# Down-projection sweeps: a denser schedule of seven-product units, with vector and scalar engine work reordered around pairs of them

A Trainium2 kernel in raw Bass, reviewed for correctness before it was run.

## The reference

~~~python
import math
import jax, jax.numpy as jnp
from jax import lax
import numpy as np
D_MODEL = 2048
BATCH = 1
SEQ = 256
DEPTH = 1
CHUNK = 64
EPS = 1e-6
GMLP_BLOCK = 128
GMLP_WIDTH = D_MODEL // 2
GMLP_GROUPS = 8
GMLP_GROUP_DIM = GMLP_WIDTH // GMLP_GROUPS
HEAD_DIM = 64
N_Q_HEADS = 16
N_KV_HEADS = 4
GQA_GROUP = N_Q_HEADS // N_KV_HEADS
WINDOW = 128
WINDOW_CHUNKS = WINDOW // CHUNK
Q_WIDTH = N_Q_HEADS * HEAD_DIM
KV_WIDTH = N_KV_HEADS * HEAD_DIM
N_BUCKETS = 32
MAX_DISTANCE = 128
D_FF = 4 * D_MODEL
CONV_WIDTH = 3
OFF_U = 0
OFF_V = OFF_U + GMLP_WIDTH
OFF_Q = OFF_V + GMLP_WIDTH
OFF_K = OFF_Q + Q_WIDTH
OFF_KV = OFF_K + KV_WIDTH
OFF_GA = OFF_KV + KV_WIDTH
OFF_GB = OFF_GA + D_MODEL
IN_COLS = OFF_GB + D_MODEL
kernel_name = "hybrid_gmlp_swa_sink_block"
def rms_norm(x, g):
    xf = x.astype(jnp.float32)
    y = xf * lax.rsqrt(jnp.mean(xf * xf, axis=-1, keepdims=True) + EPS)
    return (y * g.astype(jnp.float32)).astype(x.dtype)
def layer_norm(x, g, b):
    xf = x.astype(jnp.float32)
    mu = jnp.mean(xf, axis=-1, keepdims=True)
    var = jnp.mean(jnp.square(xf - mu), axis=-1, keepdims=True)
    y = (xf - mu) * lax.rsqrt(var + EPS)
    return (y * g.astype(jnp.float32) + b.astype(jnp.float32)).astype(x.dtype)
def t5_bucket(rel):
    nb = N_BUCKETS // 2
    ret = (rel > 0).astype(jnp.int32) * nb
    n = jnp.abs(rel)
    max_exact = nb // 2
    nf = jnp.maximum(n, 1).astype(jnp.float32)
    large = max_exact + (jnp.log(nf / max_exact) / math.log(MAX_DISTANCE / max_exact)
                         * (nb - max_exact)).astype(jnp.int32)
    large = jnp.minimum(large, nb - 1)
    return ret + jnp.where(n < max_exact, n, large)
def gmlp_branch(u, v, ln_v_g, ln_v_b, w_spatial, b_spatial):
    b, s, _ = v.shape
    v = layer_norm(v, ln_v_g, ln_v_b)
    vb = v.reshape(b, s // GMLP_BLOCK, GMLP_BLOCK, GMLP_GROUPS, GMLP_GROUP_DIM)
    pos = jnp.arange(GMLP_BLOCK)
    mask = (pos[None, :] // CHUNK) <= (pos[:, None] // CHUNK)
    ws = jnp.where(mask[None], w_spatial, jnp.zeros((), w_spatial.dtype))
    sp = jnp.einsum('gij,bnjgc->bnigc', ws, vb) + b_spatial.T[None, None, :, :, None]
    return u * sp.reshape(b, s, GMLP_WIDTH)
def swa_branch(q, k, v, rel_bias, sinks):
    b, s, _ = q.shape
    nc = s // CHUNK
    kw = WINDOW_CHUNKS * CHUNK
    qc = q.reshape(b, nc, CHUNK, N_KV_HEADS, GQA_GROUP, HEAD_DIM)
    pad = (WINDOW_CHUNKS - 1) * CHUNK
    def band(t):
        tp = jnp.pad(t, ((0, 0), (pad, 0), (0, 0)))
        tp = tp.reshape(b, nc + WINDOW_CHUNKS - 1, CHUNK, N_KV_HEADS, HEAD_DIM)
        parts = [tp[:, w:w + nc] for w in range(WINDOW_CHUNKS)]
        return jnp.concatenate(parts, axis=2)
    kb, vb = band(k), band(v)
    scores = jnp.einsum('bcqhgd,bckhd->bchgqk', qc, kb).astype(jnp.float32) / math.sqrt(HEAD_DIM)
    qi = jnp.arange(CHUNK)[:, None]
    kj = jnp.arange(kw)[None, :]
    rel = kj - pad - qi
    bias = rel_bias.astype(jnp.float32)[t5_bucket(rel)]
    bias = jnp.transpose(bias, (2, 0, 1)).reshape(N_KV_HEADS, GQA_GROUP, CHUNK, kw)
    scores = scores + bias[None, None]
    key_pos = jnp.arange(nc)[:, None] * CHUNK + jnp.arange(kw)[None, :] - pad
    valid = (key_pos >= 0)[None, :, None, None, None, :]
    scores = jnp.where(valid, scores, jnp.float32(-1e30))
    sink = sinks.astype(jnp.float32).reshape(N_KV_HEADS, GQA_GROUP)[None, None, :, :, None, None]
    m = jnp.maximum(jnp.max(scores, axis=-1, keepdims=True), sink)
    p = jnp.exp(scores - m)
    probs = p / (jnp.sum(p, axis=-1, keepdims=True) + jnp.exp(sink - m))
    out = jnp.einsum('bchgqk,bckhd->bcqhgd', probs.astype(v.dtype), vb)
    return out.reshape(b, s, Q_WIDTH)
def conv_ffn(h, w_up, conv_w, w_down):
    s = h.shape[1]
    up = h @ w_up
    upp = jnp.pad(up, ((0, 0), (CONV_WIDTH - 1, 0), (0, 0)))
    conv = sum(upp[:, i:i + s] * conv_w[i] for i in range(CONV_WIDTH))
    gate, val = conv[..., :D_FF], conv[..., D_FF:]
    return (jax.nn.gelu(gate, approximate=True) * val) @ w_down
def setup_inputs(seed: int = 0) -> dict:
    key = jax.random.key(seed)
    ks = jax.random.split(key, 20)
    f32 = jnp.float32
    nrm = lambda k, shp, sc: jax.random.normal(k, shp, f32) * sc
    return {
        "x": nrm(ks[0], (BATCH, SEQ, D_MODEL), 1.0),
        "ln_pre_mix": 1.0 + nrm(ks[1], (D_MODEL,), 0.05),
        "w_in": nrm(ks[2], (D_MODEL, IN_COLS), D_MODEL ** -0.5),
        "ln_v_g": 1.0 + nrm(ks[3], (GMLP_WIDTH,), 0.05),
        "ln_v_b": nrm(ks[4], (GMLP_WIDTH,), 0.02),
        "w_spatial": nrm(ks[5], (GMLP_GROUPS, GMLP_BLOCK, GMLP_BLOCK), GMLP_BLOCK ** -0.5),
        "b_spatial": 1.0 + nrm(ks[6], (GMLP_GROUPS, GMLP_BLOCK), 0.1),
        "rel_bias": nrm(ks[7], (N_BUCKETS, N_Q_HEADS), 0.2),
        "sinks": nrm(ks[8], (N_Q_HEADS,), 0.5),
        "w_a_out": nrm(ks[9], (GMLP_WIDTH, D_MODEL), GMLP_WIDTH ** -0.5),
        "w_b_out": nrm(ks[10], (Q_WIDTH, D_MODEL), Q_WIDTH ** -0.5),
        "w_o": nrm(ks[11], (D_MODEL, D_MODEL), D_MODEL ** -0.5),
        "ln_post_mix": 1.0 + nrm(ks[12], (D_MODEL,), 0.05),
        "ln_pre_ffn": 1.0 + nrm(ks[13], (D_MODEL,), 0.05),
        "w_up": nrm(ks[14], (D_MODEL, 2 * D_FF), D_MODEL ** -0.5),
        "conv_w": nrm(ks[15], (CONV_WIDTH, 2 * D_FF), CONV_WIDTH ** -0.5),
        "w_down": nrm(ks[16], (D_FF, D_MODEL), D_FF ** -0.5),
        "ln_post_ffn": 1.0 + nrm(ks[17], (D_MODEL,), 0.05),
    }
def reference(x, ln_pre_mix, w_in, ln_v_g, ln_v_b, w_spatial, b_spatial, rel_bias, sinks,
              w_a_out, w_b_out, w_o, ln_post_mix, ln_pre_ffn, w_up, conv_w, w_down,
              ln_post_ffn):
    for _ in range(DEPTH):
        h = rms_norm(x, ln_pre_mix)
        proj = h @ w_in
        z = jax.nn.gelu(proj[..., OFF_U:OFF_Q], approximate=True)
        u, v_sg = z[..., :GMLP_WIDTH], z[..., GMLP_WIDTH:]
        q = proj[..., OFF_Q:OFF_K]
        k = proj[..., OFF_K:OFF_KV]
        v = proj[..., OFF_KV:OFF_GA]
        gate_a = jax.nn.sigmoid(proj[..., OFF_GA:OFF_GB])
        gate_b = jax.nn.sigmoid(proj[..., OFF_GB:])
        y_a = gmlp_branch(u, v_sg, ln_v_g, ln_v_b, w_spatial, b_spatial) @ w_a_out
        y_b = swa_branch(q, k, v, rel_bias, sinks) @ w_b_out
        mix = (gate_a * y_a + gate_b * y_b) @ w_o
        x = x + rms_norm(mix, ln_post_mix)
        h2 = rms_norm(x, ln_pre_ffn)
        x = x + rms_norm(conv_ffn(h2, w_up, conv_w, w_down), ln_post_ffn)
    return x
_drawn_inputs = setup_inputs
def setup_inputs(seed=0):
    import zlib
    import numpy as np
    out = dict(_drawn_inputs(seed))
    spreads = {}
    factors = {'ln_v_b': 5.617, 'sinks': 8.0}
    for name, (base, spread) in spreads.items():
        noise = np.random.default_rng([zlib.crc32(name.encode()), seed]).standard_normal(out[name].shape)
        drawn = base * np.exp(spread * noise) if base else spread * noise
        out[name] = __import__('jax').numpy.asarray(drawn.astype(out[name].dtype))
    for name, factor in factors.items():
        out[name] = (out[name] * factor).astype(out[name].dtype)
    return out
~~~

## The kernel before

This version passed the check below.

Parts that the change does not touch are left out, as marked.

~~~python
import math
from contextlib import ExitStack
import concourse.bass as bass
from concourse import mybir
ALU = mybir.AluOpType
ACT = mybir.ActivationFunctionType
AX = mybir.AxisListType
F32 = mybir.dt.float32
F32R = mybir.dt.float32r
P = 128
S = 256
T = S // P
D = 2048
KD = D // P
GW = 1024
G8 = GW // P
CHUNK = 64
HD = 64
HQ = 16
HKV = 4
REP = HQ // HKV
QW = HQ * HD
KVW = HKV * HD
BUCKETS = 32
FF = 4 * D
EPS = 1e-6
OFF_V = GW
OFF_Q = 2 * GW
OFF_GA = OFF_Q + QW + 2 * KVW
REL = 192
UNIT = 2048
HALF = UNIT // 2
RAW = 4
RING = 4
GC = 256
SW = 1024
STORED = FF // GC - 2
FIRST = (3, 2)
DOWN_SEVENS = ((3, 5, 6, 8, 10, 11, 13, 15, 16, 18, 20, 21, 23, 25, 26, 28),
               (2, 4, 5, 7, 9, 10, 12, 14, 15, 17, 19, 20, 22, 24, 25, 27))
N_VSG = 0
N_QKV = N_VSG + KD
N_U = N_QKV + 2 * 2 * (QW + 2 * KVW) // GC
N_GATE = N_U + 2 * 2 * GW // GC
N_Y = N_GATE + 2 * 2 * 2 * D // GC
N_WO = N_Y + 2 * 2 * D // GC
N_UP = N_WO + 2 * KD
N_DOWN = N_UP + 2 * 2 * 2 * FF // GC
N_END = N_DOWN + 2 * FF // P
G_QKV = 0
G_U = G_QKV + (QW + 2 * KVW) // GC
G_GATE = G_U + GW // GC
G_Y = G_GATE + 2 * D // GC
G_UP = G_Y + 2 * D // GC
G_END = G_UP + 2 * FF // GC
XPIECES = ((0, 1), (1, 2), (2, 3), (3, 4), (4, 6), (6, 8), (8, 16))
def block_program(nc, x, x_t, pre_gains, w_in, ln_v_g, ln_v_b, w_spatial, b_spatial, rel_bias, sinks, w_a_out, w_b_out,
                  w_o, ln_post_mix, w_up, conv_w, w_down, ln_post_ffn, bucket_onehot, out):
    x = x.rearrange("b s d -> (b s) d")
    out = out.rearrange("b s d -> (b s) d")
    bias_rows = nc.dram_tensor("bias_rows", (CHUNK, HQ * REL), F32, kind="Internal").ap()
    token_forms = nc.dram_tensor("token_forms", (STORED, P, 12 * P), F32, kind="Internal").ap()
# ... lines 63 to 65 left out
    with ExitStack() as ctx:
        def sb(name, shape, dt=F32):
            return ctx.enter_context(nc.sbuf_tensor(name, shape, dt))
        def sem(name):
            return ctx.enter_context(nc.semaphore(name))
# ... lines 71 to 155 left out
        def given(unit):
            return unit.sweep.src[:, unit.k:unit.k + 2, :].rearrange("p k s -> p (k s)")[:, P:4 * P]
        def two(v):
            return v.rearrange("p (b c) -> p b c", b=2)
        def quarters(block):
            return block.rearrange("p (a b c) -> p a b c", a=2, b=2)
        def part_of_actT(k):
            return actT[:, k:k + 2, :, :].rearrange("p k a s -> p (k a s)")
        EARLY = 2
        early_hi = [part_of_actT(8 + 4 * h) for h in range(EARLY)]
        early_lo = [part_of_actT(10 + 4 * h) for h in range(EARLY)]
        ps = ctx.enter_context(nc.psum_tensor("ps", [P, 8, 512], F32))
# ... lines 168 to 256 left out
        MIX_IN, LNV, MIX_OUT, FFN_IN, FFN_OUT = 0, 2, 4, 6, 8
        SWEEP_MIX, SWEEP_FFN = 10, 14
        ZSUM, ZNEG = 18, 20
        LAST_SQ, LAST_SUM = (22, 23), (24, 25)
        WARM, WARM_OUT = 28, 29
        ROOT, RECIP = 32, 64
        MAX, TOP, SHIFT, SINKEXP, SUM, DEN, RDEN = range(7)
        ATT = (10, 9)
        SHIFTED = (6, 5)
        XC = 512
        WARM_PASSES = 9
        SUMS, HALVES_HI = 7, 5
        class Sweep:
            def __init__(self, index, start, units, sevens, src, sums, s123, s4, p_bank, behind=None, block_sums=None):
                self.index, self.start, self.units, self.sevens = index, start, units, sevens
                self.src, self.sums, self.s123, self.s4, self.p_bank = src, sums, s123, s4, p_bank
# ... lines 273 to 281 left out
        WO_SEVENS = (3, 5)
# ... lines 283 to 285 left out
        FORMS = (0, len(WO_SEVENS), len(WO_SEVENS) + len(DOWN_SEVENS[0]))
        class Unit:
            def __init__(self, sweep, u):
                self.sweep = sweep
                self.k = 2 * u
                self.before = sweep.start + 2 * u
                self.slot = u % RAW
                self.landed = 16 * (self.before // 2 // RAW + 1)
                sevens = [x for x in sweep.sevens if x < u]
                self.forms = FORMS[sweep.index] + len(sevens)
                self.place = sweep.place + 2 * (u - len(sevens))
                self.freed = sweep.start + 2 * (sevens[-1] + 1 if sevens else 0)
                self.seven = u in sweep.sevens
                self.first = u == sweep.sevens[0]
                self.last = u == sweep.sevens[-1]
                self.early_sums = self.first or self.seven and u - 2 not in sweep.sevens
            def free_at(self, j):
                place = self.place + j
                return self.sweep.done[place - RING] if place >= RING else self.sweep.ring_start + place - RING + 1
        WO_SUMS, WO_HALVES, DOWN_SUMS, DOWN_HI, DOWN_LO = SUMS * FORMS[1], HALVES_HI * FORMS[1], 3, 4, 3
        class DownUnit(Unit):
            def __init__(self, sweep, u):
                super().__init__(sweep, u)
                self.stored = sweep.stored <= u < STORED
                n = self.forms - FORMS[1]
                self.summed, self.hi, self.lo = WO_SUMS + DOWN_SUMS * n, WO_HALVES + DOWN_HI * n, WO_HALVES + DOWN_LO * n
                self.turn, self.part, self.part_landed = n, n % 2, 16 * (n // 2 + 1)
                used = [w.start + 2 * v + 2 for w in (down0, down1) for v in w.sevens]
                self.part_free = used[n - 2] if n > 1 else N_DOWN
                self.last_seven_done = used[n - 1] if n else N_DOWN
                self.pair = self.place % RING // 2
                before = [Unit(w, v) for w in (down0, down1)[:sweep.index] for v in range(w.stored, STORED)
                          if v not in w.sevens and (w is not sweep or v < u)]
                self.x_lo_at = 16 * (1 + sum(v.place % RING // 2 == self.pair for v in before))
        CONV = 6
        YS = 3
        def head_at(i):
            return i // REP * REP + i % 2 * 2 + i % REP // 2
        def att_base(kv, n):
            return kv * sum(ATT) + n * ATT[0]
        block = ctx.enter_context(nc.Block())
        @block.sync
        def _(sp):
            def load(m, slot, src):
                if not (isinstance(m, int) and m == 0):
                    sp.wait_ge(lo_ready, 8 * m + (2 * slot - 6))
                dst = raw[:, slot, :].rearrange("p (k c) -> p k c", k=src.shape[1])
                sp.dma_start(dst, src).then_inc(raw_landed[slot], 16)
            def load_x(i):
                k0, k1 = XPIECES[i]
# ... lines 336 to 347 left out
            for c, landed in enumerate((second_half_landed, raw_landed[0])):
                sp.dma_start(raw[:, 0, HALF + c * 512:HALF + (c + 1) * 512],
                             w_in[:, 1, OFF_V + c * 512:OFF_V + (c + 1) * 512]).then_inc(landed, 16)
            for k, landed in ((2, third_half_landed), (3, raw_landed[1])):
                load_x(k)
                sp.dma_start(raw[:, 1, k % 2 * HALF:(k % 2 + 1) * HALF], w_in[:, k, OFF_V:OFF_V + SW]).then_inc(landed, 16)
            for s in (2, 3):
                load_x(s + 2)
# ... lines 356 to 380 left out
            for s in range(RAW):
                sp.wait_ge(lo_ready, N_UP + 2 * s - 6)
                both = w_up[:, 4 * s:4 * s + 4, :].rearrange("p k (g c) -> p g k c", g=2)[:, :, :, 0:GC]
                sp.dma_start(raw[:, s, :].rearrange("p (g k c) -> p g k c", g=2, k=4), both).then_inc(raw_landed[s], 16)
            def store_token_forms(u):
                sp.wait_ge(tokens_lo, u + 1)
# ... lines 387 to 395 left out
            def load_token_forms(unit):
                parts = token_forms[unit.k // 2, :, :]
                if unit.seven:
                    if unit.part_landed > 16:
                        sp.wait_ge(half_used, unit.part_free)
                    sp.dma_start(s_parts[:, unit.part, :].bitcast(F32), parts[:, P:12 * P]).then_inc(s_parts_landed[unit.part], 16)
                else:
                    sp.wait_ge(half_used, unit.free_at(1))
                    sp.dma_start(xs[:, 1, 2 * unit.pair:2 * unit.pair + 2, :].rearrange("p k s -> p (k s)").bitcast(F32),
                                 parts[:, 0:4 * P]).then_inc(x_lo_landed[unit.pair], 16)
            for sweep in (down0, down1):
                for u in range(sweep.units):
                    unit = DownUnit(sweep, u)
                    sp.wait_ge(lo_ready, unit.before - 6)
                    sp.dma_start(raw[:, unit.slot, :].rearrange("p (k c) -> p k c", k=2),
                                 w_down[:, unit.k:unit.k + 2, (sweep.index - 1) * SW:sweep.index * SW])\
                      .then_inc(raw_landed[unit.slot], 16)
                    if sweep is down0 and u == 2:
                        store_token_forms(STORED - 1)
                    if sweep is down0 and u == FIRST[0]:
                        sp.wait_ge(token_forms_stored, 16 * STORED)
                    if sweep.stored <= u - 1 < STORED:
                        load_token_forms(DownUnit(sweep, u - 1))
            sp.wait_ge(lo_ready, down1.sevens_done)
            sp.dma_start(gain2, ln_post_ffn.partition_broadcast(P)).then_inc(small["gain2"], 16)
            pieces = [(0, 0, SW), (0, SW, D)] + [(1, c, c + SW // 2) for c in range(0, D, SW // 2)]
# ... lines 422 to 442 left out
        def _(act):
            def split(m, h, fresh=False, free=None):
                if fresh and h == 2:
                    act.wait_ge(third_half_landed, 16)
                else:
                    act.wait_ge(raw_landed[h // 2], 16 * m + 16)
                if not fresh:
                    act.wait_ge(half_used, 8 * m + (h - RING + 1 if free is None else free))
                act.activation(w_hi[:, h % RING, :], raw[:, h // 2, h % 2 * HALF:(h % 2 + 1) * HALF], ACT.Copy)\
                   .then_inc(hi_ready, 1)
            def split_xs(m, h, src, free=None):
                act.wait_ge(half_used, 8 * m + (h - RING + 1 if free is None else free))
                act.activation(xs[:, 0, h % RING, :], src, ACT.Copy)
                split(m, h, free=free)
            def copy_out(g, bank, used):
                act.wait_ge(half_used, used)
                if not (isinstance(g, int) and g == 0):
                    act.wait_ge(summed, g)
                act.activation(lo_part, ps[:, bank:bank + 2, S:2 * S], ACT.Copy).then_inc(copied, 1)
            def split_x(k):
# ... lines 463 to 465 left out
                act.activation(actT[:, k, 0, :], xT[:, k, :], ACT.Copy, scale=gvec[:, 0, k:k + 1]).then_inc(hi_split, 1)
            def split_rows(which, before, quarter):
                for k in range(4 * quarter, 4 * quarter + 4):
                    act.wait_ge(tr_done, before + k + 1)
                    act.activation(actT[:, k, 0, :], ps[:, 4 + k % 4, 0:S], ACT.Copy, scale=gvec[:, which, k:k + 1])\
                       .then_inc(hi_split, 1)
# ... lines 472 to 620 left out
            def y_turn(i, first=False):
                m = i + N_Y // 8
                g = 4 * i + G_Y
                for h in range(8):
# ... lines 625 to 642 left out
                    if h == (4 if first else 3):
                        if first:
                            act.wait_ge(scaled, G_Y)
                        for off in (0, KD):
                            part = gates[:, bass.ds(4 * i + off, 4), :]
                            act.activation(part, part, ACT.Sigmoid).then_inc(sig_done, 1)
                    if h == 5 and not first:
                        copy_out(g, 0, 8 * m + 2)
# ... lines 651 to 655 left out
            def round_given(unit):
                block = raw[:, unit.slot, :]
                act.wait_ge(raw_landed[unit.slot], unit.landed)
                act.wait_ge(half_used, unit.freed)
                act.activation(b_hi[:, B2:BT], block[:, 2 * BLK:4 * BLK], ACT.Copy).then_inc(form_hi, 1)
                act.activation(b_hi[:, B1:B2], block[:, 0:BLK], ACT.Copy).then_inc(form_hi, 1)
                act.activation(a_hi, given(unit), ACT.Copy).then_inc(form_hi, 1)
            def round_sums(unit):
                n = SUMS * unit.forms
                sums = unit.sweep.sums
                act.wait_ge(form_summed, n + 2)
                act.activation(b_hi[:, BT:BT + 2 * BLK], sums[:, 0, :], ACT.Copy).then_inc(form_hi, 1)
                act.wait_ge(form_summed, n + 6)
                act.activation(s_hi[:, 0:3 * P], unit.sweep.s123, ACT.Copy)
                act.activation(s_hi[:, 3 * P:4 * P], unit.sweep.s4, ACT.Copy).then_inc(form_hi, 1)
                act.wait_ge(form_summed, n + 7)
                act.activation(b_hi[:, BT + 2 * BLK:BT + 4 * BLK], sums[:, 1, :], ACT.Copy).then_inc(hi_ready, 2)
            def b_half(unit, j):
                slot = (unit.place + j) % RING
                act.wait_ge(half_used, unit.free_at(j))
                act.activation(xs[:, 0, slot, :], unit.sweep.src[:, unit.k + j, :], ACT.Copy)
                act.wait_ge(raw_landed[unit.slot], unit.landed)
                act.activation(w_hi[:, slot, :], raw[:, unit.slot, j * HALF:(j + 1) * HALF], ACT.Copy).then_inc(hi_ready, 1)
            def round_given_blocks(unit):
                block = raw[:, unit.slot, :]
                act.wait_ge(raw_landed[unit.slot], unit.landed)
                act.wait_ge(half_used, unit.part_free)
                act.activation(b22_parts[unit.part][0], block[:, 3 * BLK:4 * BLK], ACT.Copy).then_inc(form_hi, 1)
                act.activation(a_parts[:, unit.part, :], given(unit), ACT.Copy).then_inc(form_hi, 1)
                if unit.turn:
                    act.wait_ge(first_products_done, unit.turn)
                act.activation(two(pair_hi), quarters(block)[:, :, 0, :], ACT.Copy).then_inc(form_hi, 1)
            def round_block_sums(unit):
                sums = unit.sweep.block_sums
                act.wait_ge(form_summed, unit.summed + 1)
                if unit.turn:
                    act.wait_ge(middle_products_done, unit.turn)
                act.activation(b_hi[:, BT:BT + 2 * BLK], sums[:, 0, :], ACT.Copy).then_inc(form_hi, 1)
                act.wait_ge(form_summed, unit.summed + 3)
                act.wait_ge(half_used, unit.last_seven_done)
                act.activation(b_hi[:, BT + 2 * BLK:BT + 4 * BLK], sums[:, 1, :], ACT.Copy).then_inc(hi_ready, 2)
            def middle(sweep, behind_first=None):
                for u in sweep.middle:
                    unit = Unit(sweep, u) if sweep is wo_sweep else DownUnit(sweep, u)
                    if unit.seven and sweep is wo_sweep:
                        round_given(unit)
                        round_sums(unit)
                    elif unit.seven:
                        round_given_blocks(unit)
                        round_block_sums(unit)
                        if unit.first and behind_first:
                            behind_first()
                    else:
                        b_half(unit, 0)
                        b_half(unit, 1)
            def copy_p1(sweep):
                act.wait_ge(half_used, sweep.sevens_done)
                act.activation(sweep.sums[:, 1, 0:BLK], ps[:, sweep.p_bank, :], ACT.Copy).then_inc(u_copied, 1)
            act.wait_ge(br_lo, 4)
            for t in range(T):
                act.dma_start(x2[:, t, :], x[t * P:(t + 1) * P, :]).then_inc(x2_landed[t], 16)
            act.dma_start(gain, ln_post_mix.partition_broadcast(P)).then_inc(small["gain"], 16)
            for h in range(2 * WO_SEVENS[0]):
                b_half(Unit(wo_sweep, h // 2), h % 2)
                if h == 1:
                    copy_out(G_UP - 2, 0, N_WO - 2)
                if h == 3:
                    copy_out(G_UP - 1, 2, N_WO)
            act.wait_ge(y_step, YS * D // GC)
            middle(wo_sweep)
            for h in range(wo_sweep.left[0] * 2, KD):
                if h == KD - 1:
                    copy_p1(wo_sweep)
                b_half(Unit(wo_sweep, h // 2), h % 2)
            for i in range(2):
# ... lines 731 to 773 left out
            def round_tokens(it, first):
# ... lines 775 to 779 left out
                act.activation(st_s_hi, token_sums[:], ACT.Copy).then_inc(tokens_hi, 1)
            def up_turn(it, forms=True, first_forms=False):
                m = it + N_UP // 8
                for h in range(8):
# ... lines 784 to 838 left out
        def _(dve):
            def split(m, h, shifted=True):
                dve.wait_ge(hi_ready, 8 * m + (h + 1))
                lo = w_lo_shifted[h % RING] if shifted else w_lo[:, h % RING, :]
                dve.tensor_tensor(lo, raw[:, h // 2, h % 2 * HALF:(h % 2 + 1) * HALF],
                                  w_hi[:, h % RING, :].bitcast(F32), ALU.subtract).then_inc(lo_ready, 1)
            def split_xs(m, h, src):
                dve.wait_ge(hi_ready, 8 * m + (h + 1))
                dve.tensor_tensor(xs[:, 1, h % RING, :], src, xs[:, 0, h % RING, :].bitcast(F32), ALU.subtract)
                split(m, h, shifted=False)
            def add_out(g, bank, dst):
                dve.wait_ge(copied, g + 1)
                dve.tensor_tensor(dst, ps[:, bank:bank + 2, 0:S], lo_part, ALU.add).then_inc(summed, 1)
            def add_scaled(g, bank, dst):
                add_out(g, bank, dst)
                dve.wait_ge(summed, g + 1)
                dve.tensor_tensor(dst, dst, rrow[:].unsqueeze(1).broadcast_to([P, 2, S]), ALU.mult).then_inc(scaled, 1)
            def mean_square(col, width, t, sem, count):
                dve.wait_ge(sem, count)
                c = stat[:, col + t:col + t + 1]
                dve.tensor_scalar(c, c, 1.0 / width, EPS, ALU.mult, ALU.add).then_inc(ms_done, 1)
            def recip(col, t, before):
                dve.wait_ge(rt_done, before + t + 1)
                dve.reciprocal(stat[:, RECIP + col + t:RECIP + col + t + 1], stat[:, ROOT + col + t:ROOT + col + t + 1])\
                   .then_inc(rs_done, 1)
                dve.wait_ge(rs_done, before + t + 1)
            def split_x(k):
                if k < 2:
# ... lines 867 to 992 left out
            def gate_turn(kv, n, first=False):
# ... lines 994 to 1027 left out
                dve.wait_ge(att, at + 2)
                dve.tensor_tensor(sc, sc, spread(TOP), ALU.subtract).then_inc(att, 1)
                dve.tensor_tensor(soft[:, SHIFT, :], sink[:, heads], soft[:, TOP, :], ALU.subtract).then_inc(att, 1)
                split(m, 4)
                split(m, 5)
# ... lines 1033 to 1057 left out
            def branch(g, bank, c, which, is_out=False):
                done = YS * c
                if which == 0:
                    if not is_out:
                        add_out(g, bank, ysum)
                    dve.wait_ge(summed, g + 1)
                    dve.tensor_tensor(yprod, ysum, gates[:, bass.ds(2 * c, 2), :], ALU.mult).then_inc(y_step, 1)
                else:
                    dve.wait_ge(y_step, done + 1)
                    add_out(g, bank, ysum)
                    dve.wait_ge(summed, g + 1)
                    dve.tensor_tensor(ysum, ysum, gates[:, bass.ds(2 * c + KD, 2), :], ALU.mult).then_inc(y_step, 1)
                    dve.wait_ge(y_step, done + 2)
# ... lines 1071 to 1107 left out
            def sum_forms(unit, done):
# ... lines 1109 to 1115 left out
                s1, s2, s3 = (sweep.s123[:, q * P:(q + 1) * P] for q in range(3))
                dve.wait_ge(lo_ready, done)
                dve.wait_ge(raw_landed[unit.slot], unit.landed)
                dve.tensor_tensor(s1, a21, a22, ALU.add).then_inc(form_summed, 1)
                dve.tensor_tensor(t13, quarters(block)[:, :, 1, :], quarters(block)[:, 0, :, :], ALU.subtract).then_inc(form_summed, 1)
                dve.wait_ge(form_summed, n + 1)
                dve.tensor_tensor(s2, s1, a11, ALU.subtract).then_inc(form_summed, 1)
                dve.tensor_tensor(s3, a11, a21, ALU.subtract).then_inc(form_summed, 1)
                dve.wait_ge(form_summed, n + 2)
                dve.tensor_tensor(t2, b22, sweep.sums[:, 0, 0:BLK], ALU.subtract).then_inc(form_summed, 1)
                dve.wait_ge(form_summed, n + 3)
                dve.tensor_tensor(sweep.s4, a12, s2, ALU.subtract).then_inc(form_summed, 1)
                dve.wait_ge(form_summed, n + 5)
                dve.tensor_tensor(t4, b21, t2, ALU.subtract).then_inc(form_summed, 1)
            def sum_blocks(unit, done):
                sums = unit.sweep.block_sums
                block = raw[:, unit.slot, :]
                t2, t4 = sums[:, 1, 0:BLK], sums[:, 1, BLK:2 * BLK]
                b21, b22 = block[:, 2 * BLK:3 * BLK], block[:, 3 * BLK:4 * BLK]
                dve.wait_ge(lo_ready, done)
                dve.wait_ge(raw_landed[unit.slot], unit.landed)
                dve.tensor_tensor(two(sums[:, 0, :]), quarters(block)[:, :, 1, :], quarters(block)[:, 0, :, :], ALU.subtract)\
                   .then_inc(form_summed, 1)
                dve.wait_ge(form_summed, unit.summed + 1)
                dve.tensor_tensor(t2, b22, sums[:, 0, 0:BLK], ALU.subtract).then_inc(form_summed, 1)
                dve.wait_ge(form_summed, unit.summed + 2)
                dve.tensor_tensor(t4, b21, t2, ALU.subtract).then_inc(form_summed, 1)
            def rest(lo, full, hi):
                return dve.tensor_tensor(lo, full, hi.bitcast(F32), ALU.subtract)
            def rest_of_given(unit):
                n = HALVES_HI * unit.forms
                dve.wait_ge(form_hi, n + 1)
                rest(b_lo[:, B2:BT], raw[:, unit.slot, 2 * BLK:4 * BLK], b_hi[:, B2:BT]).then_inc(form_lo, 1)
                dve.wait_ge(form_hi, n + 2)
                rest(b_lo[:, B1:B2], raw[:, unit.slot, 0:BLK], b_hi[:, B1:B2]).then_inc(form_lo, 1)
                dve.wait_ge(form_hi, n + 3)
                rest(a_lo, given(unit), a_hi).then_inc(form_lo, 1)
            def rest_of_sums(unit):
                n = HALVES_HI * unit.forms
                sweep = unit.sweep
                dve.wait_ge(form_hi, n + 4)
                rest(b_lo[:, BT:BT + 2 * BLK], sweep.sums[:, 0, :], b_hi[:, BT:BT + 2 * BLK]).then_inc(form_lo, 1)
                dve.wait_ge(form_hi, n + 5)
                rest(s_lo[:, 0:3 * P], sweep.s123, s_hi[:, 0:3 * P])
                rest(s_lo[:, 3 * P:4 * P], sweep.s4, s_hi[:, 3 * P:4 * P]).then_inc(form_lo, 1)
                dve.wait_ge(hi_ready, unit.before + 2)
                rest(b_lo[:, BT + 2 * BLK:BT + 4 * BLK], sweep.sums[:, 1, :], b_hi[:, BT + 2 * BLK:BT + 4 * BLK])\
                    .then_inc(lo_ready, 2)
            def rest_of_given_blocks(unit):
                block = raw[:, unit.slot, :]
                dve.wait_ge(form_hi, unit.hi + 3)
                rest(two(pair_lo), quarters(block)[:, :, 0, :], two(pair_hi)).then_inc(form_lo, 1)
                rest(b22_parts[unit.part][1], block[:, 3 * BLK:4 * BLK], b22_parts[unit.part][0]).then_inc(form_lo, 1)
            def rest_of_block_sums(unit):
                sums = unit.sweep.block_sums
                dve.wait_ge(form_hi, unit.hi + 4)
                rest(b_lo[:, BT:BT + 2 * BLK], sums[:, 0, :], b_hi[:, BT:BT + 2 * BLK]).then_inc(form_lo, 1)
                dve.wait_ge(hi_ready, unit.before + 2)
                rest(b_lo[:, BT + 2 * BLK:BT + 4 * BLK], sums[:, 1, :], b_hi[:, BT + 2 * BLK:BT + 4 * BLK])\
                    .then_inc(lo_ready, 2)
            def stored_unit(unit):
                for j in range(2):
                    slot = (unit.place + j) % RING
                    dve.wait_ge(hi_ready, unit.before + j + 1)
                    rest(w_lo[:, slot, :], raw[:, unit.slot, j * HALF:(j + 1) * HALF], w_hi[:, slot, :]).then_inc(lo_ready, 1)
            def down_middle(sweep):
                for u in sweep.middle:
                    unit = DownUnit(sweep, u)
                    if not unit.seven:
                        stored_unit(unit)
                    else:
                        if not unit.first:
                            sum_blocks(unit, unit.before)
                        rest_of_given_blocks(unit)
                        rest_of_block_sums(unit)
            def b_half(unit, j):
                slot = (unit.place + j) % RING
                dve.wait_ge(hi_ready, unit.before + j + 1)
                rest(xs[:, 1, slot, :], unit.sweep.src[:, unit.k + j, :], xs[:, 0, slot, :])
                rest(w_lo[:, slot, :], raw[:, unit.slot, j * HALF:(j + 1) * HALF], w_hi[:, slot, :]).then_inc(lo_ready, 1)
            def middle(sweep):
                for u in sweep.middle:
                    unit, after = Unit(sweep, u), Unit(sweep, u + 1)
                    if unit.seven:
                        if not unit.early_sums:
                            sum_forms(unit, unit.before)
                        rest_of_given(unit)
                        rest_of_sums(unit)
                    else:
                        if after.early_sums:
                            sum_forms(after, unit.before)
                        b_half(unit, 0)
                        b_half(unit, 1)
            def sum_products(sweep):
                u, n = sweep.sums, 4 * sweep.index
                p5, p6, p7 = (ps[:, sweep.p_bank + q, :] for q in (1, 2, 3))
# ... lines 1212 to 1218 left out
            def add_sums(sweep, used):
                dve.wait_ge(half_used, used)
                dve.wait_ge(u_summed, 4 * sweep.index + 4)
                for t in range(T):
                    part = two(sweep.sums[:, t, :])
                    dve.tensor_tensor(part, ps[:, 4 + 2 * t:6 + 2 * t, :], part, ALU.add).then_inc(c_summed, 1)
            for h in range(2 * WO_SEVENS[0]):
                unit = Unit(wo_sweep, h // 2)
# ... lines 1227 to 1267 left out
            def first_columns_mean(sweep_col, i, sq_count, tot_count):
# ... lines 1269 to 1272 left out
                dve.wait_ge(tot_done, tot_count)
                dve.tensor_scalar(part, part, 1.0 / D, EPS, ALU.mult, ALU.add).then_inc(tot_done, 1)
            def last_mean(col, i, sq_count, tot_count):
                dve.wait_ge(sq_done, sq_count)
# ... lines 1277 to 1318 left out
            def conv(g, local, it, src, dst, tile0):
                done = CONV * local
                dve.wait_ge(summed, g + 1)
                dve.tensor_tensor(src[:, :, 2:], src[:, :, 2:], rrow[:].unsqueeze(1).broadcast_to([P, 2, S]), ALU.mult)\
                   .then_inc(normed, 1)
# ... lines 1324 to 1326 left out
                for a in range(2):
                    dve.tensor_scalar(dst[:, a, :], src[:, a, 2:2 + S], w(2, a), None, ALU.mult).then_inc(conv_step, 1)
                for i in (1, 0):
                    for a in range(2):
# ... lines 1331 to 1456 left out
        def _(pe):
# ... lines 1458 to 1565 left out
            def half_v(k):
# ... lines 1567 to 1571 left out
                else:
                    pe.wait_ge(lo_split, k + 1)
                    pe.wait_ge(hi_ready, k + 1)
                for xpart, wpart in ((x_hi, w_hi), (x_lo, w_hi), (x_hi, w_lo)):
                    if wpart is w_lo:
                        pe.wait_ge(lo_ready, k + 1)
                    elif k < 2 and xpart is x_lo:
                        pe.wait_ge(lo_split, k + 1)
                    for c in range(2):
                        if k < 2 and c == 1 and xpart is x_hi and wpart is w_hi:
                            pe.wait_ge(hi_ready, k + 1)
                        for t in range(T):
                            ins = pe.matmul(ps[:, 4 + 2 * t + c, :], xpart[:, t * P:(t + 1) * P],
# ... lines 1585 to 1588 left out
            def bank_free(g):
                if not (isinstance(g, int) and g < 2):
                    pe.wait_ge(summed, g - 1)
            def group_turn(m, g, after=None):
                for h in range(0, 8, 2):
                    if h % 4 == 0:
# ... lines 1595 to 1612 left out
            def bias_table():
# ... lines 1614 to 1616 left out
                pe.matmul(ps[:, 4, 0:REL], relperm, onehot[:], start=True, stop=True).then_inc(bias_mm, 1)
            group_turn(N_QKV // 8, 0, {3: lambda: pe.wait_ge(rrow_done, 1), 5: bias_table})
            with pe.Fori(1, (N_U - N_QKV) // 8) as i:
                group_turn(i + N_QKV // 8, 2 * i)
# ... lines 1621 to 1697 left out
            def seven_products(unit):
# ... lines 1699 to 1707 left out
                def a_sum(q):
                    return sums_hi[:, q * P:(q + 1) * P], sums_lo[:, q * P:(q + 1) * P]
                def b(at):
                    return b_hi[:, at:at + BLK], b_lo[:, at:at + BLK]
                def together(products):
                    for x_part, y_part in ((0, 0), (0, 1), (1, 0)):
                        for x, y, bank, alone in products:
                            ins = pe.matmul(ps[:, bank, :], x[x_part], y[y_part],
                                            start=(unit.first and alone and x_part + y_part == 0),
                                            stop=(unit.last and alone and x_part == 1))
                    return ins
                p1 = (a_given(0), b(B1), p_bank, True)
                p2 = (a_given(2), b(B2), c_bank + 2, False)
                p3 = (a_sum(3), b22_parts[unit.part] if down else b(B2 + BLK), c_bank + 3, False)
                p4 = (a_given(1), b(BT + 3 * BLK), c_bank, False)
                p5 = (a_sum(0), b(BT), p_bank + 1, True)
                p6 = (a_sum(1), b(BT + 2 * BLK), p_bank + 2, True)
                p7 = (a_sum(2), b(BT + BLK), p_bank + 3, True)
                if down:
                    pe.wait_ge(form_hi, unit.hi + 3)
                    pe.wait_ge(s_parts_landed[unit.part], unit.part_landed)
                pe.wait_ge(form_lo, unit.lo + 1 if down else HALVES_HI * unit.forms + 3)
                firsts = together((p1, p2))
                if down:
                    firsts.then_inc(first_products_done, 1)
                pe.wait_ge(form_lo, unit.lo + 3 if down else HALVES_HI * unit.forms + 5)
                middles = together((p3, p5, p7))
                if down:
                    middles.then_inc(middle_products_done, 1)
                pe.wait_ge(lo_ready, unit.before + 2)
                together((p4, p6)).then_inc(half_used, 2)
            def ordinary(unit, j, first=False, last=False):
                if unit.sweep is not wo_sweep and unit.stored and j == 0:
                    pe.wait_ge(x_lo_landed[unit.pair], unit.x_lo_at)
                half_b(unit.before + j + 1, (unit.place + j) % RING, 4 - unit.sweep.p_bank, first, last)
            def middle(sweep):
                for u in sweep.middle:
                    unit = Unit(sweep, u) if sweep is wo_sweep else DownUnit(sweep, u)
                    if unit.seven:
                        seven_products(unit)
                    else:
                        ordinary(unit, 0)
                        ordinary(unit, 1)
            for h in range(2 * WO_SEVENS[0]):
                ordinary(Unit(wo_sweep, h // 2), h % 2, first=h == 0)
            pe.wait_ge(summed, G_UP)
            middle(wo_sweep)
            for h in range(wo_sweep.left[0] * 2, KD):
# ... lines 1756 to 1803 left out
            for h in range(2 * FIRST[0]):
                ordinary(DownUnit(down0, h // 2), h % 2, first=h == 0)
            pe.wait_ge(summed, G_END)
            middle(down0)
            for h in range(down0.left[0] * 2, FF // P):
# ... lines 1809 to 1817 left out
_INS = ["x", "x_t", "pre_gains", "w_in", "ln_v_g", "ln_v_b", "w_spatial", "b_spatial", "rel_bias", "sinks", "w_a_out",
        "w_b_out", "w_o", "ln_post_mix", "w_up", "conv_w", "w_down", "ln_post_ffn"]
_OUTS = [((1, S, D), "float32")]
# ... lines 1821 to 1829 left out
def kernel(**inputs):
# ... lines 1831 to 1841 left out
    for name in _INS + ["bucket_onehot"]:
        a = bucket_onehot() if name == "bucket_onehot" else _np.ascontiguousarray(laid[name])
        arrays[f"in_{name}_dram"] = a
        args.append(nc.dram_tensor(f"in_{name}_dram", a.shape, _mybir.dt.from_np(a.dtype), kind="ExternalInput").ap())
    for i, (shape, dtype) in enumerate(_OUTS):
        dt = _mybir.dt.from_np(_np.dtype(dtype))
        args.append(nc.dram_tensor(f"out_{i}_dram", shape, dt, kind="ExternalOutput").ap())
# ... lines 1849 to 1853 left out
~~~

## The change

The change raises the units computed with seven products instead of eight from 16 to 17 in each down-projection sweep. To feed the denser pairs, ScalarE rounds the first half of the ordinary unit behind a pair while it is still inside the second seven. VectorE forms the next seven's block differences early, and its residual work is cut into smaller steps. TensorE's product order stays the same; only its first `form_lo` threshold moves, to match the new order of the residuals.

~~~diff
--- before.py
+++ after.py
@@ -35,10 +35,10 @@
 GC = 256
 SW = 1024
 STORED = FF // GC - 2
 FIRST = (3, 2)
-DOWN_SEVENS = ((3, 5, 6, 8, 10, 11, 13, 15, 16, 18, 20, 21, 23, 25, 26, 28),
-               (2, 4, 5, 7, 9, 10, 12, 14, 15, 17, 19, 20, 22, 24, 25, 27))
+DOWN_SEVENS = ((3, 5, 6, 8, 9, 11, 13, 14, 16, 17, 19, 21, 22, 24, 25, 27, 29),
+               (2, 4, 5, 7, 8, 10, 12, 13, 15, 16, 18, 20, 21, 23, 24, 26, 28))
 N_VSG = 0
 N_QKV = N_VSG + KD
 N_U = N_QKV + 2 * 2 * (QW + 2 * KVW) // GC
 N_GATE = N_U + 2 * 2 * GW // GC
@@ -306,8 +306,10 @@
         class DownUnit(Unit):
             def __init__(self, sweep, u):
                 super().__init__(sweep, u)
                 self.stored = sweep.stored <= u < STORED
+                self.second = self.seven and u - 1 in sweep.sevens and u + 1 in sweep.middle and u + 1 not in sweep.sevens
+                self.behind_second = not self.seven and u in sweep.middle and u - 1 in sweep.sevens and u - 2 in sweep.sevens
                 n = self.forms - FORMS[1]
                 self.summed, self.hi, self.lo = WO_SUMS + DOWN_SUMS * n, WO_HALVES + DOWN_HI * n, WO_HALVES + DOWN_LO * n
                 self.turn, self.part, self.part_landed = n, n % 2, 16 * (n // 2 + 1)
                 used = [w.start + 2 * v + 2 for w in (down0, down1) for v in w.sevens]
@@ -675,14 +677,16 @@
                 act.wait_ge(half_used, unit.free_at(j))
                 act.activation(xs[:, 0, slot, :], unit.sweep.src[:, unit.k + j, :], ACT.Copy)
                 act.wait_ge(raw_landed[unit.slot], unit.landed)
                 act.activation(w_hi[:, slot, :], raw[:, unit.slot, j * HALF:(j + 1) * HALF], ACT.Copy).then_inc(hi_ready, 1)
-            def round_given_blocks(unit):
+            def round_given_blocks(unit, between=None):
                 block = raw[:, unit.slot, :]
                 act.wait_ge(raw_landed[unit.slot], unit.landed)
                 act.wait_ge(half_used, unit.part_free)
                 act.activation(b22_parts[unit.part][0], block[:, 3 * BLK:4 * BLK], ACT.Copy).then_inc(form_hi, 1)
                 act.activation(a_parts[:, unit.part, :], given(unit), ACT.Copy).then_inc(form_hi, 1)
+                if between:
+                    between()
                 if unit.turn:
                     act.wait_ge(first_products_done, unit.turn)
                 act.activation(two(pair_hi), quarters(block)[:, :, 0, :], ACT.Copy).then_inc(form_hi, 1)
             def round_block_sums(unit):
@@ -700,14 +704,16 @@
                     if unit.seven and sweep is wo_sweep:
                         round_given(unit)
                         round_sums(unit)
                     elif unit.seven:
-                        round_given_blocks(unit)
+                        after = DownUnit(sweep, u + 1)
+                        round_given_blocks(unit, between=(lambda: b_half(after, 0)) if unit.second else None)
                         round_block_sums(unit)
                         if unit.first and behind_first:
                             behind_first()
                     else:
-                        b_half(unit, 0)
+                        if sweep is wo_sweep or not unit.behind_second:
+                            b_half(unit, 0)
                         b_half(unit, 1)
             def copy_p1(sweep):
                 act.wait_ge(half_used, sweep.sevens_done)
                 act.activation(sweep.sums[:, 1, 0:BLK], ps[:, sweep.p_bank, :], ACT.Copy).then_inc(u_copied, 1)
@@ -1160,35 +1166,74 @@
                 rest(s_lo[:, 3 * P:4 * P], sweep.s4, s_hi[:, 3 * P:4 * P]).then_inc(form_lo, 1)
                 dve.wait_ge(hi_ready, unit.before + 2)
                 rest(b_lo[:, BT + 2 * BLK:BT + 4 * BLK], sweep.sums[:, 1, :], b_hi[:, BT + 2 * BLK:BT + 4 * BLK])\
                     .then_inc(lo_ready, 2)
-            def rest_of_given_blocks(unit):
-                block = raw[:, unit.slot, :]
-                dve.wait_ge(form_hi, unit.hi + 3)
-                rest(two(pair_lo), quarters(block)[:, :, 0, :], two(pair_hi)).then_inc(form_lo, 1)
-                rest(b22_parts[unit.part][1], block[:, 3 * BLK:4 * BLK], b22_parts[unit.part][0]).then_inc(form_lo, 1)
-            def rest_of_block_sums(unit):
-                sums = unit.sweep.block_sums
-                dve.wait_ge(form_hi, unit.hi + 4)
-                rest(b_lo[:, BT:BT + 2 * BLK], sums[:, 0, :], b_hi[:, BT:BT + 2 * BLK]).then_inc(form_lo, 1)
-                dve.wait_ge(hi_ready, unit.before + 2)
-                rest(b_lo[:, BT + 2 * BLK:BT + 4 * BLK], sums[:, 1, :], b_hi[:, BT + 2 * BLK:BT + 4 * BLK])\
-                    .then_inc(lo_ready, 2)
+            def stored_half(unit, j):
+                slot = (unit.place + j) % RING
+                dve.wait_ge(hi_ready, unit.before + j + 1)
+                rest(w_lo[:, slot, :], raw[:, unit.slot, j * HALF:(j + 1) * HALF], w_hi[:, slot, :]).then_inc(lo_ready, 1)
             def stored_unit(unit):
                 for j in range(2):
-                    slot = (unit.place + j) % RING
-                    dve.wait_ge(hi_ready, unit.before + j + 1)
-                    rest(w_lo[:, slot, :], raw[:, unit.slot, j * HALF:(j + 1) * HALF], w_hi[:, slot, :]).then_inc(lo_ready, 1)
+                    stored_half(unit, j)
+            def half_behind_second(unit, seven):
+                slot = unit.place % RING
+                dve.wait_ge(hi_ready, seven.before + 1)
+                rest(w_lo[:, slot, :], raw[:, unit.slot, 0:HALF], w_hi[:, slot, :]).then_inc(lo_ready, 1)
+            def block_differences(unit, previous):
+                block = raw[:, unit.slot, :]
+                dve.wait_ge(form_lo, previous.lo + 3)
+                dve.wait_ge(raw_landed[unit.slot], unit.landed)
+                dve.tensor_tensor(two(unit.sweep.block_sums[:, 0, :]), quarters(block)[:, :, 1, :], quarters(block)[:, 0, :, :],
+                                  ALU.subtract).then_inc(form_summed, 1)
+            def second_difference(unit, previous):
+                sums = unit.sweep.block_sums
+                dve.wait_ge(form_summed, unit.summed + 1)
+                dve.wait_ge(lo_ready, previous.before + 2 + previous.second)
+                dve.tensor_tensor(sums[:, 1, 0:BLK], raw[:, unit.slot, 3 * BLK:4 * BLK], sums[:, 0, 0:BLK], ALU.subtract)\
+                   .then_inc(form_summed, 1)
+            def rest_of_second_block(unit):
+                dve.wait_ge(form_hi, unit.hi + 1)
+                rest(b22_parts[unit.part][1], raw[:, unit.slot, 3 * BLK:4 * BLK], b22_parts[unit.part][0]).then_inc(form_lo, 1)
+            def last_difference(unit):
+                sums = unit.sweep.block_sums
+                dve.wait_ge(form_summed, unit.summed + 2)
+                dve.tensor_tensor(sums[:, 1, BLK:2 * BLK], raw[:, unit.slot, 2 * BLK:3 * BLK], sums[:, 1, 0:BLK], ALU.subtract)\
+                   .then_inc(form_summed, 1)
+            def rest_of_pair(unit):
+                dve.wait_ge(form_hi, unit.hi + 3)
+                rest(two(pair_lo), quarters(raw[:, unit.slot, :])[:, :, 0, :], two(pair_hi)).then_inc(form_lo, 1)
+            def rest_of_first_sums(unit):
+                dve.wait_ge(form_hi, unit.hi + 4)
+                rest(b_lo[:, BT:BT + 2 * BLK], unit.sweep.block_sums[:, 0, :], b_hi[:, BT:BT + 2 * BLK]).then_inc(form_lo, 1)
+            def rest_of_second_sums(unit):
+                dve.wait_ge(hi_ready, unit.before + 2)
+                rest(b_lo[:, BT + 2 * BLK:BT + 4 * BLK], unit.sweep.block_sums[:, 1, :], b_hi[:, BT + 2 * BLK:BT + 4 * BLK])\
+                    .then_inc(lo_ready, 2)
             def down_middle(sweep):
+                previous = None
                 for u in sweep.middle:
-                    unit = DownUnit(sweep, u)
-                    if not unit.seven:
-                        stored_unit(unit)
+                    unit, after = DownUnit(sweep, u), DownUnit(sweep, u + 1)
+                    if unit.seven:
+                        if unit.first:
+                            rest_of_second_block(unit)
+                        else:
+                            second_difference(unit, previous)
+                            rest_of_second_block(unit)
+                            last_difference(unit)
+                        rest_of_pair(unit)
+                        rest_of_first_sums(unit)
+                        if after.seven:
+                            block_differences(after, unit)
+                        if unit.second:
+                            half_behind_second(after, unit)
+                        rest_of_second_sums(unit)
+                        previous = unit
                     else:
-                        if not unit.first:
-                            sum_blocks(unit, unit.before)
-                        rest_of_given_blocks(unit)
-                        rest_of_block_sums(unit)
+                        if not unit.behind_second:
+                            stored_half(unit, 0)
+                        if after.seven:
+                            block_differences(after, previous)
+                        stored_half(unit, 1)
             def b_half(unit, j):
                 slot = (unit.place + j) % RING
                 dve.wait_ge(hi_ready, unit.before + j + 1)
                 rest(xs[:, 1, slot, :], unit.sweep.src[:, unit.k + j, :], xs[:, 0, slot, :])
@@ -1725,9 +1770,9 @@
                 p7 = (a_sum(2), b(BT + BLK), p_bank + 3, True)
                 if down:
                     pe.wait_ge(form_hi, unit.hi + 3)
                     pe.wait_ge(s_parts_landed[unit.part], unit.part_landed)
-                pe.wait_ge(form_lo, unit.lo + 1 if down else HALVES_HI * unit.forms + 3)
+                pe.wait_ge(form_lo, unit.lo + 2 if down else HALVES_HI * unit.forms + 3)
                 firsts = together((p1, p2))
                 if down:
                     firsts.then_inc(first_products_done, 1)
                 pe.wait_ge(form_lo, unit.lo + 3 if down else HALVES_HI * unit.forms + 5)
~~~

## The check

The check is the build for the chip, then a run in the instruction-level simulator with its race detector on. The run must end, and the outputs must be finite and agree with the reference within bounds. The ways it can end:

A. it passes
B. a data race: two accesses to the same memory (SBUF, PSUM or DRAM) that nothing orders, a PSUM bank conflict among them
C. a semaphore race: a wait that different increments can meet, or an increment or clear that is not ordered with a wait and can change what the wait sees
D. deadlock or hang: instructions wait on each other for ever, whether the build finds the cycle, the simulator stops, or the run times out
E. NaN or inf turns up in an output or on the way
F. wrong values: finite, but they differ from the reference by more than the check allows
G. a read of memory that was never written or still holds another tile's data, or an access out of bounds
H. the build refuses the kernel: no space, an operand or instruction that the hardware rules do not allow, or a check of the builder such as low-precision accumulation
I. the chip stops the program with an error

## The review, before the run

**`hi_ready` and `lo_ready` around a pair (highest risk).** Take sevens 5 and 6 with ordinary unit 7, and let B be unit 6's `before`.
- ScalarE now runs `b_half(after, 0)` inside `round_given_blocks`, so `hi_ready` goes B, B+1, B+3, B+4.
- `half_behind_second` waits for `seven.before + 1`, which is exactly that half. `rest_of_second_sums` waits for B+2, which only the jump to B+3 meets.
- VectorE moves `lo_ready` B, B+1, B+3, B+4 in the same order. TensorE's `pe.wait_ge(lo_ready, unit.before + 2)` is met only at B+3, and unit 7's halves need B+3 and B+4.
- SP's raw reloads wait at even values (`unit.before - 6`). The odd B+1 therefore releases nothing early, and slot 6 is reloaded only after its last reader.
- `second` and `behind_second` select matching units: 7, 10, 15, 18, 23, 26 in `down0` and 6, 9, 14, 17, 22, 25 in `down1`. No half is done twice or skipped.

**`form_lo`.** The order is now b22, pair, first sums. Products p1 and p2 need the pair, so `unit.lo + 2` is right. p3 needs b22, which `lo + 3` covers. There are still three increments per seven.

**`form_hi`.** `rest_of_second_block` waits for `hi + 1`, which is the b22 copy. There are still four increments per seven.

**`form_summed`.** There are three per seven. The early `block_differences(after, …)` comes after this unit's third increment, so it is the next unit's +1. Every non-first seven has its predecessor inside `middle`, so it is called exactly once for each.

**`block_sums` reuse.**
- Row 0 is rewritten after `wait_ge(form_lo, previous.lo + 3)`. That covers VectorE's residual read and, through `hi + 4`, ScalarE's read. The read in `second_difference` is closed by the wait in `last_difference`.
- Row 1 is rewritten after `previous.before + 2 + previous.second`, which is the exact final count in both cases.
- The Trainium skill's page "VectorE: DVE Perf Modes" says program order does not make a same-engine read-after-write safe. Each of the difference steps has its own wait.

**Ring and parts.**
- `w_hi`, `w_lo` and `xs` for the early half are guarded by `free_at(0)`, two ordinary units back. Unit 7 at place 8 waits for place 4, which is unit 2. VectorE inherits that order through `hi_ready`.
- `b22_parts` and `a_parts` are guarded by `part_free`; the pair by `first_products_done`; the sums by `middle_products_done` and `last_seven_done`.

**Deadlock.**
- The early half and the early differences need raw block u+1. SP loads it once `lo_ready` shows unit u−3 finished and after the token load for u−1. That token load waits only on units already behind.
- No engine waits on work placed later in its own stream. ScalarE issues the half before the pair copy, and VectorE asks for it afterwards.

**Ranges.**
- `down0` now ends its middle at 29 and `down1` at 28. Unit 29 is below `STORED = 30`, so its token forms exist.
- The look-ahead `DownUnit(sweep, u + 1)` reaches n = 34 against 34 entries in `used`, indexing at most 33.
- The last sevens are lone, so `lo_ready >= down1.sevens_done` still means the last block sums were consumed before `gain2` loads.

**Least trust: the boundary between the sweeps.** `down0` now has 15 ordinary units. If `down1` continues the ring, as the generic place arithmetic suggests, it starts at place 30 (slot 2) instead of 32 (slot 0). Its first seven has n = 17 and so takes part 1. The tail of `down0` is only units 30 and 31. Visible code derives all of this from `place`, `pair`, `part` and `left[0]`, and the wo sweep already runs with a two-unit tail. A fixed half number in the omitted tail code would break here, but nothing visible suggests one.

**Numerics.** One more seven per sweep, with the same hi/lo splitting, changes rounding only slightly. No new memory is read unwritten, and no new operand form appears.

Chances: A 84%, B 4%, C 2%, D 4%, E 1%, F 3%, G 1%, H 1%, I 0%.
Forecast: A.

## The result

The version passed the check. It also gave the right result on a Trainium2 chip.

## An earlier try

An earlier version of this change failed with a data race:

~~~text
RaceCondition: Single-core race (core 0)
READ(actT) without proper synchronization with prior op WRITE(actT) which is DVE instruction #1523, but this READ is only synchronized with DVE instructions through #1522.
Prior Instruction I-3914 : DVE TensorTensor wait:S[form_hi]>=13 out=[dt.float32r@actT_set+3584:[[8192, 128], [1, 1024]]] in=[dt.float32@raw_set+6144:[[8192, 128], [1024, 2], [1, 512]], dt.float32@actT_set:[[8192, 128], [1, 1024]]] op=AluOpType.subtract  update:S[form_lo]++1
Current Instruction I-8194 :  PE Matmult out=[dt.float32@ps_set:[[4096, 128], [1, 512]]] in=[dt.float32r@actT_set+3584:[[8192, 128], [1, 512]], dt.float32r@a_parts_set:[[768, 128], [1, 128]]] start_tensor_calc=False stop_tensor_calc=False tile_size=(128, 128) tile_position=(0, 0) 
~~~

From that version to this one:

~~~diff
--- before.py
+++ after.py
@@ -1765,19 +1765,19 @@
                 p2 = (a_given(2), b(B2), c_bank + 2, False)
                 p3 = (a_sum(3), b22_parts[unit.part] if down else b(B2 + BLK), c_bank + 3, False)
                 p4 = (a_given(1), b(BT + 3 * BLK), c_bank, False)
                 p5 = (a_sum(0), b(BT), p_bank + 1, True)
                 p6 = (a_sum(1), b(BT + 2 * BLK), p_bank + 2, True)
                 p7 = (a_sum(2), b(BT + BLK), p_bank + 3, True)
                 if down:
                     pe.wait_ge(form_hi, unit.hi + 3)
                     pe.wait_ge(s_parts_landed[unit.part], unit.part_landed)
-                pe.wait_ge(form_lo, unit.lo + 1 if down else HALVES_HI * unit.forms + 3)
+                pe.wait_ge(form_lo, unit.lo + 2 if down else HALVES_HI * unit.forms + 3)
                 firsts = together((p1, p2))
                 if down:
                     firsts.then_inc(first_products_done, 1)
                 pe.wait_ge(form_lo, unit.lo + 3 if down else HALVES_HI * unit.forms + 5)
                 middles = together((p3, p5, p7))
                 if down:
                     middles.then_inc(middle_products_done, 1)
                 pe.wait_ge(lo_ready, unit.before + 2)
                 together((p4, p6)).then_inc(half_used, 2)
~~~

## Which parts matter

Each of these was run through the same check:

- the change without its part at lines 39 to 40 (from `DOWN_SEVENS = ((3, 5, 6, 8, 10, 11, 13, 15, 16, 18, 20, 21, 23, 25, 26`) of the kernel before: passed the check
- the change without its part at lines 1164 to 1729 (from `def rest_of_given_blocks(unit):`) of the kernel before: passed the check

## Why

The orderings of `form_lo`, `hi_ready`/`lo_ready`, and `block_sums` carry the most risk in this change.

**`form_lo` and the pair residual (decided by a run).** The old VectorE order wrote the pair residual at `lo + 1`, the b22 residual at `lo + 2` and the first sums at `lo + 3`. The new order calls `rest_of_second_block` first and `rest_of_pair` second, so the pair residual becomes `lo + 2`.

TensorE's p1 and p2 read the pair. The new wait `pe.wait_ge(form_lo, unit.lo + 2 if down else ...)` therefore covers them. p3, p5 and p7 wait for `unit.lo + 3`, which covers the b22 residual and the first sums.

The earlier try differs only in keeping `unit.lo + 1`, and it raced. The reported write waits for `S[form_hi]>=13` and reads `raw_set+6144`. `WO_HALVES` is 5 × 2 = 10, so `unit.hi + 3` is 13 for the first down seven. That is unit 3 of `down0`, in raw slot 3, and 3 × 2048 = 6144. The write is thus its pair residual. The matmul was ordered only through the VectorE instruction just before it, which in code order is the b22 residual at `lo + 1`.

Leaving out lines 1164 to 1729 removes the VectorE reorder and the TensorE threshold together, and that version passed. Old order with old threshold holds, new with new holds, and new with old races.

**`hi_ready` and `lo_ready` behind a pair.** Let B be `before` of the second seven. ScalarE's early `b_half(after, 0)` adds one, its block sums add two, and `b_half(unit, 1)` adds one: B+1, B+3, B+4. VectorE follows in the same order:
- `half_behind_second` waits for `seven.before + 1`, met by the early half.
- `rest_of_second_sums` waits for `unit.before + 2`, first met at B+3.
- TensorE's `pe.wait_ge(lo_ready, unit.before + 2)` is likewise first met at B+3.

If VectorE had this order while ScalarE kept the old one, B+1 would be met by the sums' jump to B+2, before the half was rounded. That mix was not run. The reverse mix is the run without lines 1164 to 1729: ScalarE's early half with VectorE's old order. It passed, since `stored_unit` waits for B+3, when both are done.

**`block_sums`.** Row 0 of the next seven is written early, after `dve.wait_ge(form_lo, previous.lo + 3)`. That increment comes from the residual that waits for `unit.hi + 4`, so ScalarE's rounding of row 0 and VectorE's own read are both over.

Row 1 is rewritten after `lo_ready` reaches `previous.before + 2 + previous.second`, when the previous seven's second sums have been consumed. Dropping the first wait and moving the differences ahead of the residual would let VectorE overwrite row 0 while ScalarE reads it (not run).

**Ring slots and progress.** The early half still passes `act.wait_ge(half_used, unit.free_at(j))` and `raw_landed`. SP's load of that raw block waits for `lo_ready` of units at least three behind the second seven, and the token load ahead of it in SP's stream waits for `half_used` of earlier units. Nothing it needs comes from the pair rounding that ScalarE does afterwards.

**The extra seven.** With 17 sevens per sweep, the look-ahead `DownUnit(sweep, u + 1)` reaches n = 34 and indexes at most `used[33]` of 34 entries. The version with the old `DOWN_SEVENS` also passed, so the reorder holds on both schedules.

**Not settled.** No run shown removes the ScalarE reorder on its own, or the `DownUnit` part. Any tail code that depends on the odd number of ordinary units is left out above; the pass and the chip run speak for it. No run shows how much speed the change gains.

## On a chip

The chip run is reported to have given the right result, so agreement there is no longer open for that run. A simulator pass by itself may leave open effects of real engine timing; the changed code guards against the stale same-engine reads described on the Trainium skill's page "VectorE: DVE Perf Modes" with a wait between its dependent VectorE steps. Behaviour over repeated runs rests on nothing shown.

## The review in hindsight

The forecast was right, and one decisive step was re-counting `form_lo` after the reorder: "Products p1 and p2 need the pair, so `unit.lo + 2` is right." The earlier try failed at exactly this threshold, with the old value `unit.lo + 1`.

The second sound step was writing out the actual values "B, B+1, B+3, B+4" instead of comparing counts per unit. This showed that a wait for B+2 is first met at B+3, so the early half does not release a wait meant for the sums. The list of units behind a pair also matches `DOWN_SEVENS` in both sweeps.

The place it trusted least, the boundary between the sweeps, was a fair choice because the tail code is left out, and it held. The place where the change had really gone wrong before was the `form_lo` threshold, which the review closed in two sentences. One slip stands in it: `RAW` is 4, so "slot 6" must mean the slot of unit 6. No other flaw shows in what the printed code lets one check.

## What to carry to other kernels

When the steps of a producer that share one counting semaphore are reordered, recount for each consumer which step its threshold now stands for. The total per trip can stay the same while an old threshold names a different buffer, as `lo + 1` did here. Where steps add unequal amounts, write out the values the semaphore really takes and see which step first meets each wait. Keep the reorder and the threshold change together, because either old pair or new pair can hold while a mix races.
